# A change to a kernel

A Trainium2 kernel in raw Bass. Each change is traced through the code before it is run; then its result is given, and at the end why.

## The inputs

From the reference program:

~~~python
D_MODEL = 1024
BATCH = 1
SEQ = 256
DEPTH = 1
DEC_BATCH = 1
DEC_SEQ = 512
PAST_LEN = 128
GRID_W = 64
D_MIX = D_MODEL
D_ATTN = D_MIX // 2
D_CONV = D_MIX - D_ATTN
HEAD_DIM = 64
N_HEADS = D_ATTN // HEAD_DIM
NA_ROWS_MAX = 8
NA_COLS = 16
CONV_WIDTH = 31
N_GROUPS = 4
EXPERTS_PER_GROUP = 8
N_EXPERTS = N_GROUPS * EXPERTS_PER_GROUP
TOP_K = 2
D_EXPERT = D_MODEL // 2
MOE_BLOCK = 128
EPS = 1e-6
D_IN = 3 * D_ATTN + 2 * D_CONV
kernel_name = 'hymba_natten_conformer_hmoe_encoder'
_drawn_inputs = setup_inputs
def setup_inputs(seed: int = 0) -> dict:
    key = jax.random.key(seed)
    ks = jax.random.split(key, 24)
    f32 = jnp.float32
    nrm = lambda k, s, sc: jax.random.normal(k, s, f32) * sc
    return {
        'x_prompt': nrm(ks[0], (BATCH, SEQ, D_MODEL), 1.0),
        'x_sample': nrm(ks[1], (DEC_BATCH, DEC_SEQ, D_MODEL), 1.0),
        'norm1_g': 1.0 + nrm(ks[2], (DEPTH, D_MODEL), 0.02),
        'w_in': nrm(ks[3], (DEPTH, D_MODEL, D_IN), D_MODEL ** -0.5),
        'rpb': nrm(ks[4], (DEPTH, N_HEADS, 2 * NA_ROWS_MAX - 1, 2 * NA_COLS - 1), 0.1),
        'attn_out_g': 1.0 + nrm(ks[5], (DEPTH, D_ATTN), 0.02),
        'conv_w': nrm(ks[6], (DEPTH, CONV_WIDTH, D_CONV), CONV_WIDTH ** -0.5),
        'conv_b': nrm(ks[7], (DEPTH, D_CONV), 0.02),
        'conv_ln_g': 1.0 + nrm(ks[8], (DEPTH, D_CONV), 0.02),
        'conv_ln_b': nrm(ks[9], (DEPTH, D_CONV), 0.02),
        'conv_out_g': 1.0 + nrm(ks[10], (DEPTH, D_CONV), 0.02),
        'w_out': nrm(ks[11], (DEPTH, D_MIX, D_MODEL), D_MIX ** -0.5),
        'norm2_g': 1.0 + nrm(ks[12], (DEPTH, D_MODEL), 0.02),
        'w_group': nrm(ks[13], (DEPTH, D_MODEL, N_GROUPS), D_MODEL ** -0.5),
        'b_group': nrm(ks[14], (DEPTH, N_GROUPS), 0.01),
        'w_expert': nrm(ks[15], (DEPTH, N_GROUPS, D_MODEL, EXPERTS_PER_GROUP), D_MODEL ** -0.5),
        'b_expert': nrm(ks[16], (DEPTH, N_GROUPS, EXPERTS_PER_GROUP), 0.01),
        'w_e_gate': nrm(ks[17], (DEPTH, N_EXPERTS, D_MODEL, D_EXPERT), D_MODEL ** -0.5),
        'w_e_up': nrm(ks[18], (DEPTH, N_EXPERTS, D_MODEL, D_EXPERT), D_MODEL ** -0.5),
        'w_e_down': nrm(ks[19], (DEPTH, N_EXPERTS, D_EXPERT, D_MODEL), D_EXPERT ** -0.5),
        'final_g': 1.0 + nrm(ks[20], (D_MODEL,), 0.02),
    }
def setup_inputs(seed=0):
    import zlib
    import numpy as np
    out = dict(_drawn_inputs(seed))
    spreads = {}
    factors = {'conv_ln_g': 2.76,
     'conv_out_g': 2.671,
     'b_group': 15.766,
     'b_expert': 15.764,
     'final_g': 8.711,
     'attn_out_g': 4.898,
     'conv_ln_b': 5.516,
     'norm2_g': 3.916}
    for name, (base, spread) in spreads.items():
        noise = np.random.default_rng([zlib.crc32(name.encode()), seed]).standard_normal(out[name].shape)
        drawn = base * np.exp(spread * noise) if base else spread * noise
        out[name] = __import__('jax').numpy.asarray(drawn.astype(out[name].dtype))
    for name, factor in factors.items():
        out[name] = (out[name] * factor).astype(out[name].dtype)
    return out
~~~

## The kernel

This version passes the check below. Parts that the changes do not touch are left out, as marked.

~~~python
from contextlib import ExitStack
import numpy as np
import concourse.bass as bass
from concourse import mybir
ALU = mybir.AluOpType
ACT = mybir.ActivationFunctionType
F32 = mybir.dt.float32
F32R = mybir.dt.float32r
I32 = mybir.dt.int32
U32 = mybir.dt.uint32
AX = mybir.AxisListType
P = 128
D = 1024
KD = D // P
GRID = 64
LS, LP = 512, 256
T = LS + LP
NT = T // P
NTS = LS // P
SAMPLE, PROMPT = slice(0, LS), slice(LS, T)
RS, RP = LS // GRID, LP // GRID
H, DH = 8, 64
# ... lines 23 to 25 left out
HALO = TAPS // 2
# ... lines 27 to 36 left out
G, EG = 4, 8
# ... lines 38 to 40 left out
BLK = 64
MAXB = 2 * T // BLK + E
NR = G + E
# ... lines 44 to 48 left out
NB = MAXB + 2
# ... lines 50 to 53 left out
VARIANTS = [(RS, 16, 0, 0, 32), (RS, 16, 16, 8, 32), (RS, 16, 48, 32, 32), (RP, 32, 0, 0, 64), (RP, 32, 32, 0, 64)]
NV = len(VARIANTS)
VARIANT_OF = [0, 1, 1, 2, 3, 4]
KEY_COLUMNS_AT = [0, 8, 24, 32]
# ... lines 58 to 60 left out
STRIP_AT = [sum(STRIP_SIZE[:i]) for i in range(NV)]
STRIPS = sum(STRIP_SIZE)
# ... lines 63 to 73 stand in the diff
X_BACK = (0, 1, 3, 4, 2, 5)
W_OUT_FROM, W_OUT_AT = (0, 1, 1, 0), (0, 2, 1, 0)
# ... lines 76 to 78 left out
OUT_BANK = [(0, 1, 5)[s % 3] if s < HALF else (7, 2, 3)[s % 3] for s in range(len(OUT))]
# ... lines 80 to 82 left out
def run_column(run):
    (kind, i), sub = CHUNKS[run // 2], run % 2
    if kind == "conv":
        return 3 * DA + P * i + (0 if sub else D - DA)
    if kind == "qk":
# ... lines 88 to 118 stand in the diff
        work[name] = (COST[name[0]] if cost is None else cost, {d for d in after if d is not None})
    def in_line(name, after, cost=None, line=None):
        key = line or name[0]
        add(name, list(after) + [before.get(key)], cost)
        before[key] = name
    groups = list(GROUP_AT)
    for n, (c, g) in enumerate(groups):
        kind, i = CHUNKS[c]
        for q in range(parts_of(c, g)):
            after = []
# ... lines 129 to 138 stand in the diff
        elif kind == "conv":
            in_line(("out", c, g), [done] + ([("glu", CHUNKS.index(("conv", i - 1)), 2 + g)] if i else []), (0.5, 0.3)[g % 2])
        elif kind == "qk":
# ... lines 142 to 144 left out
    last_group = ("win", len(CHUNKS) - 1, 3, 1)
    for run in range(RUNS):
        if run >= 2:
            in_line(("load", run), [("lo", run - 2)])
# ... lines 149 to 154 stand in the diff
    for h in range(H):
        in_line(("rawl", h), [("raws",)] if h < 4 else [("sh", NT * (h // 2 - 1) - 1)])
        in_line(("bias", h), [("rawl", h)])
    for i in range(JC):
        c = CHUNKS.index(("conv", i))
        for k, (what, _) in enumerate(FIR):
# ... lines 161 to 214 left out
    for s, (n, t) in enumerate(OUT):
        after = [("wlo", n)]
# ... lines 217 to 224 left out
        in_line(("px", s), [("po", s)] + ([("rootc",)] if s == 0 else [("roota",)] if s == HALF else [])
                + ([("xload", X_BACK.index(t) // 4)] if n == 0 else []))
        if n == OUT_CHUNKS - 1:
            in_line(("sq2", t), [("px", s)] + ([("tch", t - 1)] if t == NT - 1 else []))
            in_line(("root2", t), [("sq2", t)])
# ... lines 230 to 243 stand in the diff
def plan():
    work = parts()
    number = {name: n for n, name in enumerate(work)}
    missing = {name: len(after) for name, (_, after) in work.items()}
    followers = {}
    for name, (_, after) in work.items():
        for d in after:
# ... lines 251 to 257 stand in the diff
        ready[engine][name] = at
    for name in work:
        if not missing[name]:
            release(name)
    while len(order) < len(work):
        now, engine = min((max(free[e], min(waiting.values())), e) for e, waiting in ready.items() if waiting)
# ... lines 264 to 276 left out
                release(other)
    return order
# ... lines 279 to 285 stand in the diff
GROUP_AT = accumulation_groups()
ORDER = plan()
ZERO_AFTER = {k: n for n, k in enumerate([k for k in GROUP_AT if k[0] >= ZERO_FROM][:ZERO_TILES])}
# ... lines 289 to 303 left out
def run_freed(run):
    c, sub = divmod(run, 2)
    return GROUP_AT[c, NT - 1 if CHUNKS[c][0] == "v" else 2 * sub + 1] + 1
def encoder(nc, x_prompt, x_sample, norm1, w_in, rpb, vectors, w_out, norm2, router_w, router_b,
            w_gate, w_up, w_down, final_g, y_prompt, y_sample):
    strips = nc.dram_tensor("strips", (H, STRIPS), F32, kind="Internal").ap()
    h_rows = nc.dram_tensor("h_rows", (2 * T, D // 2), F32, kind="Internal").ap()
    results = nc.dram_tensor("results", (4 * T, D // 2), F32, kind="Internal").ap()
    h_whole, results_whole = (a.rearrange("(r s) d -> r (s d)", s=2) for a in (h_rows, results))
    def rows_of(x_p, x_s, t):
        if t < NTS:
            n = P // RS
            return x_s[0].rearrange("(r c) d -> c r d", c=GRID)[n * t:n * t + n]
        n = P // RP
        return x_p[0].rearrange("(r c) d -> c r d", c=GRID)[n * (t - NTS):n * (t - NTS) + n]
    with ExitStack() as ctx:
        def sb(name, shape, dt=F32):
            return ctx.enter_context(nc.sbuf_tensor(name, shape, dt))
        def sem(name):
            return ctx.enter_context(nc.semaphore(name))
# ... lines 324 to 352 left out
        with ExitStack() as middle:
            conv_hi = middle.enter_context(nc.sbuf_tensor("conv_hi", [P, JC, T], F32R))[:]
            middle.enter_context(nc.sbuf_tensor("between", [P, 2 * ZW + FW - JC * T], F32))
            conv_lo = middle.enter_context(nc.sbuf_tensor("conv_lo", [P, JC, T], F32R))[:]
# ... lines 357 to 369 left out
        bias = mid[:, o:].rearrange("p (b v n) -> p b v n", b=4, v=NV)
        n1 = mid[:, o + 2 * NV * 256:o + 2 * NV * 256 + D]
        attn_sq = mid[:, o:o + 3 * T].rearrange("p (b n) -> p b n", b=3)
        h2 = mid[:, 0:NT * D].rearrange("p (t d) -> p t d", t=NT)
        x2T = mid[:, NT * D:NT * D + 2 * D].rearrange("p (b k n) -> p b k n", b=2, k=KD)
# ... lines 375 to 380 left out
        taken_at = [(slot2_gu if t < 4 else slot2_dn)[:, 2 * (t % 4) * D:2 * (t % 4 + 1) * D].rearrange("p (j d) -> p j d", j=2)
                    for t in range(NT)]
        FH = F // 2
# ... lines 384 to 396 left out
        sig = scr[:, 2048:2048 + T]
        n2 = sb("n2", [P, D])
# ... lines 399 to 404 stand in the diff
        n2_column = sb("n2_column", [P, KD])
        ident = sb("ident", [P, P])
        tri = sb("tri", [P, P])
        ones = sb("ones", [P, P])
# ... lines 409 to 414 left out
        ssc = sb("ssc", [P, NT]); rc = sb("rc", [P, NT])
# ... lines 416 to 436 left out
        before = after(SLOTS8 * E)
# ... lines 438 to 449 left out
        lane = sb("lane", [P, P]); tile_at = sb("tile_at", [P, NT]); block_row = sb("block_row", [P, NB]); token = sb("token", [P, 2 * NT])
# ... lines 451 to 465 left out
        gate_of = [sb(f"gate_of{q}", [P, 1]) for q in range(2)]
# ... lines 467 to 475 stand in the diff
        hhi_done = sem("hhi_done")
# ... lines 477 to 479 left out
        win_done = sem("win_done")
        copy_done = sem("copy_done")
        sig_ready, z_done, conv_done = sem("sig_ready"), sem("z_done"), sem("conv_done")
        bias_ready, zero_out, ssc_ready = sem("bias_ready"), sem("zero_out"), sem("ssc_ready")
# ... lines 484 to 490 left out
        mean_done, xc_done, xsq_done, var_done, ssl_ready, rootl, rows_done, zn_done, silu_done = (
            sem("mean_done"), sem("xc_done"), sem("xsq_done"), sem("var_done"), sem("ssl_ready"), sem("rootl"),
            sem("rows_done"), sem("zn_done"), sem("silu_done"))
        asq_added, xsq_added, csq_added = sem("asq_added"), sem("xsq_added"), sem("csq_added")
        csq_done, ssc_done, ssa_done, rootc, roota = (
            sem("csq_done"), sem("ssc_done"), sem("ssa_done"), sem("rootc"), sem("roota"))
        ahi_done, a_done, chi_done, c_done = sem("ahi_done"), sem("a_done"), sem("chi_done"), sem("c_done")
        ohi_done, osplit_done = sem("ohi_done"), sem("osplit_done")
# ... lines 499 to 507 stand in the diff
        up_in = [[sem(f"up_in{s}{q}") for q in range(2)] for s in range(SLOTS)]
# ... lines 509 to 513 left out
        xb_copied = sem("xb_copied")
# ... lines 515 to 521 stand in the diff
        sqf, rootf, fin_done, out_done = sem("sqf"), sem("rootf"), sem("fin_done"), sem("out_done")
        block = ctx.enter_context(nc.Block())
        def columns(g):
            return g // 2, (slice(LS, T) if g % 2 else slice(0, LS)), (LP if g % 2 else LS)
# ... lines 526 to 531 left out
        def in_rows(a, t):
            return a.rearrange("p (r c) -> p r c", r=RS if t < NTS else RP)
        def logits(pe, t):
# ... lines 535 to 544 stand in the diff
                if run >= 2:
                    sp.wait_ge(split_done, run - 1)
# ... lines 547 to 556 stand in the diff
            load_win(3)
            sp.dma_start(wr[:], router_w.rearrange("p (k n) -> p k n", k=KD)).then_inc(small_in, 16)
            sp.dma_start(n2_column[:], bass.AP(norm2.tensor, 0, [[1, P], [P, KD]]), allow_slow_non_contiguous=True).then_inc(small_in, 16)
            sp.dma_start(br[:], bass.AP(router_b.tensor, 0, [[0, P], [1, NR]])).then_inc(small_in, 16)
            sp.dma_start(n2[:], bass.AP(norm2.tensor, 0, [[0, P], [1, D]])).then_inc(norms_in, 16)
            def load_raw(h):
                for v, (R, nq, q0, k0, nk) in enumerate(VARIANTS):
                    src = bass.AP(strips.tensor, h * STRIPS + STRIP_AT[v] + (R - 1) * nk,
                                  [[STRIP_ROWS[v] * nk, nq], [-nk, R], [1, R * nk]])
                    sp.dma_start(bias[:, h % 4, v, :], src).then_inc(raw_in[h % 4], 16)
            def load_w_out(n):
                freed, count = ((split_done, RUNS), (win_done, len(GROUP_AT)), (osplit_done, 2), (osplit_done, 1))[n]
                sp.wait_ge(freed, count)
                part, cols = n // 2, slice(n % 2 * OUT_COLS, (n % 2 + 1) * OUT_COLS)
# ... lines 571 to 577 stand in the diff
                elif what == "raws":
# ... lines 579 to 599 left out
            def load(e, landed, to, w, ks):
# ... lines 601 to 605 left out
            def load_some(e, s, first, end):
                for l in list(in_order(s))[first:end]:
                    load(e, *l)
# ... lines 609 to 625 left out
            for l in early[0]:
                load(0, *l)
# ... lines 628 to 645 stand in the diff
                    load_expert(i, s)
# ... lines 647 to 649 left out
            rest = sp.value_load(table[0:1, 3 * E + 1:3 * E + 2], min_val=2, max_val=3)
            sp.wait_ge(y_out[1], 16 * (pairs + 2))
# ... lines 652 to 658 stand in the diff
            sp.wait_ge(out_done, 16 * NT)
        @block.gpsimd
        def _(pool):
            n_link = [0]
            def link(ins):
                n_link[0] += 1
                ins.then_inc(pch, 1)
                pool.wait_ge(pch, n_link[0])
# ... lines 667 to 673 left out
            nc.gpsimd.memset(ones[:], 1.0).then_inc(consts, 1)
# ... lines 675 to 739 left out
            def load_rows(b, q):
                nc.gpsimd.tensor_copy(idx_of[q][:], row_idx[:, bass.ds(b, 1)]).then_inc(idx_copied, 1)
# ... lines 742 to 744 left out
            def fetch(q):
                pool.indirect_dma_start(
                    out=xb2[q], out_offset=None, in_=h_rows,
                    in_offset=bass.IndirectOffsetOnAxis(ap=idx_of[q][:], axis=0),
                    bounds_check=2 * T - 1, oob_is_err=False).then_inc(xb_in[q], 16)
            def gate_column(b, q):
                nc.gpsimd.tensor_copy(gate_of[q][:], row_gates[:, bass.ds(b, 1)]).then_inc(gate_copied, 1)
            def store_rows(b, q):
                pool.wait_ge(y_evac, b + 2)
                pool.sem_inc(pool_passed, 1)
                nc.gpsimd.tensor_copy(to_of[q][:], idx[:, bass.ds(b, 1)]).then_inc(to_copied, 1)
                pool.wait_ge(to_copied, b + 1)
                pool.sem_inc(pool_passed, 1)
                pool.indirect_dma_start(
# ... lines 759 to 765 stand in the diff
            pool.wait_ge(table_ready, 1)
            pairs = pool.value_load(table[0:1, 3 * E:3 * E + 1], min_val=(E - 7) // 2, max_val=MAXPAIRS)
            rest = pool.value_load(table[0:1, 3 * E + 1:3 * E + 2], min_val=2, max_val=3)
# ... lines 769 to 801 left out
            nc.gpsimd.tensor_copy(late_token[:], row_tokens[:, bass.ds(2 * pairs + rest + 4, 1)]).then_inc(late_copied, 1)
            store_rows(2 * pairs + rest + 3, 0)
            pool.wait_ge(gate_copied, 2 * pairs + rest + 5)
            pool.sem_inc(pool_passed, 1)
            pool.wait_ge(y_out[1], 16 * (pairs + 2))
            pool.wait_ge(y_out[0], 16 * (pairs + rest + 2))
# ... lines 808 to 813 left out
        def _(pe):
            pe.wait_ge(consts, CONSTS)
            def turn_h(t):
# ... lines 817 to 819 left out
                for k in range(KD):
# ... lines 821 to 828 stand in the diff
                if q == 0:
# ... lines 830 to 835 left out
                if n == 0:
                    pe.wait_ge(h_ready, 2 * q + 2)
                    some = slice(2 * P * q, 2 * P * (q + 1))
                    for k in range(KD):
                        for m, (hi_w, hi_h) in enumerate(HI_LO):
                            mm = pe.matmul(ps[:, 0, some], w_split[:, 0, hi_w, k, :], hT[:, k // 4, hi_h, k % 4, some],
                                           start=(k == 0 and m == 0), stop=(k == KD - 1 and m == 2))
                for k in range(q * KD // parts, (q + 1) * KD // parts) if n else ():
                    for m, (hi_w, hi_h) in enumerate(HI_LO):
                        flags = dict(start=(k == 0 and m == 0), stop=(k == KD - 1 and m == 2))
                        if kind == "v":
                            mm = pe.matmul(ps[:, n % 2, 0:2 * P], hT[:, k // 4, hi_h, k % 4, g * P:(g + 1) * P],
                                           split_of(2 * c)[:, :, hi_w, k, :], **flags)
                        else:
                            sub, cols, size = columns(g)
                            mm = pe.matmul(ps[:, n % 2, 0:size], w_split[:, sub, hi_w, k, :], hT[:, k // 4, hi_h, k % 4, cols], **flags)
# ... lines 852 to 938 left out
            def out(g, second):
# ... lines 940 to 957 left out
                for k in range(second * JC // 2, (second + 1) * JC // 2):
                    for m, (hi_w, hi_m) in enumerate(HI_LO):
                        half = mT[:, 1, hi_m] if part else (conv_hi, conv_lo)[hi_m]
                        mm = pe.matmul(ps[:, OUT_BANK[g], :], half[:, k, t * P:(t + 1) * P],
                                       wo_split[W_OUT_AT[n]][:, hi_w, k, :],
                                       start=(k == 0 and m == 0), stop=(k == JC - 1 and m == 2))
                if second:
                    mm.then_inc(wout_done, 1)
            def turn_x2(t):
                pe.wait_ge(x2_done, OUT.index((OUT_CHUNKS - 1, t)) + 1)
# ... lines 968 to 970 left out
                for k in range(KD):
# ... lines 972 to 980 stand in the diff
                elif what == "ht":
                    turn_h(*a)
                elif what == "sc":
# ... lines 984 to 998 left out
                elif what == "rows":
                    pe.wait_ge(rootl, 1)
# ... lines 1001 to 1008 left out
                elif what == "po":
                    out(*a, 1)
                elif what == "tnh":
# ... lines 1012 to 1017 stand in the diff
            n = SLOTS8 * E - 1
            pe.matmul(ps[:, 0, 0:n], ones[:], before[:, 0:n], start=True, stop=False)
# ... lines 1020 to 1022 left out
            pe.matmul(ps[0:E, 1, 0:1], behind, ones[0:E, 0:1], start=True, stop=True).then_inc(order_ps, 1)
# ... lines 1024 to 1028 left out
            pe.matmul(ps[:, 1, E:2 * E], column[:, 2:3].to_broadcast([E, P]), ident[0:E, 0:E], start=True, stop=True).then_inc(order_ps, 1)
            pe.matmul(ps[:, 3, E:2 * E], token[0:E, 0:1].to_broadcast([E, P]), at_place, start=True, stop=True).then_inc(order_ps, 1)
            stay_busy(14)
            for a in range(2 * NT):
                if a % NT == 0:
                    pe.wait_ge(onehot_ready, a // NT + 1)
                for half in range(2):
                    mm = pe.matmul(ps[half * BLK:(half + 1) * BLK, 5, 0:NB], row_hot[:, a, :], block_hot[:, a, :],
# ... lines 1037 to 1040 left out
            for a in range(2 * NT):
                for half in range(2):
                    mm = pe.matmul(ps[half * BLK:(half + 1) * BLK, 2, 0:NB], row_hot[:, a, :], block_hot[:, a, :],
# ... lines 1044 to 1114 left out
            for t in range(NT):
# ... lines 1116 to 1118 left out
                for half in range(2):
                    own = slice(half * BLK, (half + 1) * BLK)
# ... lines 1121 to 1127 stand in the diff
                        mm = pe.matmul(ps[:, 6 * (t % 2) + half, :], ident[:], taken_at[t][:, j, cols],
                                       start=False, stop=(j == stored[-1]))
                mm.then_inc(late_done, 1)
        @block.scalar
# ... lines 1132 to 1163 stand in the diff
                h, v = divmod(n, NV)
                R, nq, q0, k0, nk = VARIANTS[v]
                first_row = RPBROWS // 2 - (R - 1)
# ... lines 1167 to 1171 left out
            def take_out(c, g):
                kind, i = CHUNKS[c]
                n = GROUP_AT[c, g]
                act.wait_ge(win_done, n + 1)
                if kind == "conv":
                    _, cols, size = columns(g)
# ... lines 1178 to 1180 left out
                elif kind == "qk":
                    sub, cols, size = columns(g)
# ... lines 1183 to 1249 left out
            def hi_of_w_out(n):
                act.wait_ge(wout_in[W_OUT_FROM[n]], 16 * (1 + n // 2))
                if n < 2:
                    act.wait_ge(win_done, len(GROUP_AT) - 2 * (1 - n))
# ... lines 1254 to 1258 left out
                nc.scalar.activation(wo_split[W_OUT_AT[n]][:, 0], wo_raw[W_OUT_FROM[n]], ACT.Copy).then_inc(ohi_done, 1)
            def squares_of_x2(t):
                act.wait_ge(x2_done, OUT.index((OUT_CHUNKS - 1, t)) + 1)
                if t >= 1:
                    act.wait_ge(sq2, t)
                nc.scalar.activation(junk, x[:, t, :], ACT.Square, accum_out=ss2[:, t:t + 1]).then_inc(sq2, 1)
# ... lines 1265 to 1275 stand in the diff
                elif what == "hi":
                    hi_of_run(*a)
# ... lines 1278 to 1297 left out
                elif what == "whi":
                    hi_of_w_out(*a)
                elif what == "sq2":
# ... lines 1301 to 1306 stand in the diff
            nc.scalar.activation(ex[:], dd[:], ACT.Exp).then_inc(ex_ready, 1)
            nc.scalar.activation(silu_first[:], half_neg[:, 0:1], ACT.Silu)
            act.wait_ge(gates_ps, 1)
            nc.scalar.activation(row_gates[:], ps[:, 2, 0:NB], ACT.Copy).then_inc(y_evac, 1)
            act.wait_ge(idx_ps, 1)
            nc.scalar.activation(row_tokens[:], ps[:, 5, 0:NB], ACT.Copy).then_inc(tokens_out, 1)
            act.wait_ge(table_ready, 1)
            pairs = act.value_load(table[0:1, 3 * E:3 * E + 1], min_val=(E - 7) // 2, max_val=MAXPAIRS)
            rest = act.value_load(table[0:1, 3 * E + 1:3 * E + 2], min_val=2, max_val=3)
            def expert_block(b, q, stored, evacuated=y_evac):
# ... lines 1317 to 1320 left out
                nc.scalar.activation(hbT[:, 0:KF // 2, :].rearrange("p k n -> p (k n)"), ps[:, 5, 0:KF // 2 * BLK],
                                     ACT.Copy).then_inc(ht_ready[0], 1)
# ... lines 1323 to 1341 left out
            for t in range(NT):
# ... lines 1343 to 1345 left out
                nc.scalar.activation(taken_at[t][:, 1, :], x[:, t, :], ACT.Square, accum_out=ssf[:, t:t + 1]).then_inc(sqf, 1)
        @block.vector
        def _(dve):
            n_link = [0]
            def link(ins):
                n_link[0] += 1
                ins.then_inc(dch, 1)
# ... lines 1353 to 1359 stand in the diff
                    dve.wait_ge(xps, t - 1)
                nc.vector.scalar_tensor_tensor(xs[:, t % 2, :], x[:, t, :], r1[:, t:t + 1], n1,
                                               ALU.mult, ALU.mult).then_inc(xs_ready, 1)
            def lo_of_h(t):
                dve.wait_ge(hhi_done, t + 1)
                src = ps[:, 2 + 2 * (t % 3):4 + 2 * (t % 3), :].rearrange("p a (k n) -> p a k n", n=P)
                cols = slice(t * P, (t + 1) * P)
                nc.vector.tensor_tensor(hT[:, :, 1, :, cols], src, fp32(hT[:, :, 0, :, cols]), ALU.subtract).then_inc(h_ready, 1)
            def lo_of_run(run):
# ... lines 1369 to 1385 stand in the diff
            weights = vec[:, V_CW:V_CW + JC * TAPS].rearrange("p (j k) -> p j k", j=JC)
            link(nc.vector.tensor_tensor(tap_sums, weights[:, :, 0:2 * ODDS:2], weights[:, :, 1:2 * ODDS:2], ALU.add))
            def glu(c, g):
                _, i = CHUNKS[c]
# ... lines 1390 to 1392 left out
                dve.wait_ge(win_done, GROUP_AT[c, g] + 1)
                dve.wait_ge(sig_ready, m + 1)
                first, R, n, cols = ((LS + HALO + 1) // 2, RP, LP, slice(LS, T)) if g % 2 else (0, RS, LS, slice(0, LS))
# ... lines 1396 to 1402 stand in the diff
                if h == 0:
# ... lines 1404 to 1409 left out
            def tap(j, step):
# ... lines 1411 to 1422 left out
                def to_columns(q, g):
                    R, n, at = ((RS, LS, 0), (RP, LP, LS))[g]
                    return conv_out[:, j, at:at + n].rearrange("p (c q r) -> p q r c", q=2, r=R)[:, q]
                def in_sequence(a, g):
                    R, n, at = ((RS, LS // 2, 0), (RP, LP // 2, (LS + HALO + 1) // 2))[g]
# ... lines 1428 to 1494 left out
            def added_squares(first, squares, done, j, ready):
# ... lines 1496 to 1498 left out
                nc.vector.tensor_tensor(first, first, squares, ALU.add).then_inc(ready, 1)
            def normed(j, some, rows):
                dve.wait_ge(xsq_done, j + 1)
                dve.wait_ge(rows_done, rows)
# ... lines 1503 to 1509 left out
            def with_product(g):
                n, t = OUT[g]
                r, cols = (ra if n // 2 else rc), slice(n % 2 * OUT_COLS, (n % 2 + 1) * OUT_COLS)
                if g == 0:
                    dve.wait_ge(rootc, 1)
# ... lines 1515 to 1521 stand in the diff
                nc.vector.scalar_tensor_tensor(x[:, t, cols], ps[:, OUT_BANK[g], :], r[:, t:t + 1], x[:, t, cols],
                                               ALU.mult, ALU.add).then_inc(x2_done, 1)
            def second_norm(t):
# ... lines 1525 to 1530 stand in the diff
                                               x[:, t, :].rearrange("n (p k) -> n p k", k=KD), r2[:, t:t + 1],
                                               n2[:].rearrange("n (p k) -> n p k", k=KD), ALU.mult, ALU.mult).then_inc(h2_ready, 1)
# ... lines 1533 to 1682 left out
            rest = dve.value_load(table[0:1, 3 * E + 1:3 * E + 2], min_val=2, max_val=3)
# ... lines 1684 to 1696 left out
            def expert_block(b, next_q, landed):
                hidden(b)
# ... lines 1699 to 1705 stand in the diff
            dve.wait_ge(gates_ps, 1)
# ... lines 1707 to 1783 left out
~~~

## The check

Each version is built for the chip and then run in the instruction-level simulator with its race detector on. The run must end, and the outputs must be finite and agree with the reference within bounds. A version can fail by a data race, a semaphore race, a deadlock, NaN or inf, wrong values, a read of memory that it has not written, or a refusal by the build. The simulator fills memory that was never written with NaN and refuses most reads of bytes that still belong to an earlier tile. The race detector takes semaphore waits and drains, with what follows from them, as order. Queue order serves between TensorE's matmuls and transposes, except in the row-tile case below; on another engine it does not order a compute instruction's write after an earlier compute instruction's read, whatever the distance. It also counts as data races, when nothing orders them, two engines on one PSUM bank and 32-partition quadrant, reads included; two matmuls from different row tiles of one tiling mode into one bank and quadrant; and two Pool instructions in which different Q7 cores both read or both write the same 16 partitions, the cores being counted from each operand's start partition. A wait on an engine's compute instruction covers its earlier compute instructions. Most reads of SBUF or PSUM bytes last written under another tensor's name are refused, padding included.

## Change 1, to the kernel above

~~~diff
--- before.py
+++ after.py
@@ -63,11 +63,12 @@
 V_CW, V_CB = 0, JC * TAPS
 V_LG, V_LB, V_GO = V_CB + JC, V_CB + 2 * JC, V_CB + 3 * JC
 NVEC = V_GO + KD
-CHUNKS = [('conv', 0), ('conv', 1), ('v', 0), ('v', 1), ('conv', 2), ('conv', 3), ('qk', 0), ('qk', 1), ('qk', 2), ('qk', 3)]
+CHUNKS = [("conv", 0), ("conv", 1), ("v", 0), ("v", 1), ("conv", 2), ("qk", 0), ("conv", 3), ("qk", 1), ("qk", 2), ("qk", 3)]
 RUNS = 2 * len(CHUNKS)
 PAIRS = H // 2
 ASLOTS = PAIRS * NT
-EARLY_RUNS = tuple(2 * CHUNKS.index(("v", 1)) + sub for sub in range(2))
+EARLY_RUNS = tuple(2 * CHUNKS.index(("v", i)) + sub for i in range(2) for sub in range(2))
+ON_SYNC = 4
 ZERO_FROM, ZERO_TILES = 4, 2 * NT
 OUT_COLS = 512
 OUT_CHUNKS = 2 * D // OUT_COLS
@@ -88,31 +89,31 @@
         return P * i + DA * sub
     return 2 * DA + 2 * P * i + P * sub
 HI_LO = [(0, 0), (0, 1), (1, 0)]
+FIRST_GROUPS = (0, 2, 1, 3)
 def groups_of(c):
     return NT if CHUNKS[c][0] == "v" else 4
 def parts_of(c, g):
     return 4 if CHUNKS[c][0] != "v" and g % 2 == 0 and (c, g) != (0, 0) else 2
-COST = dict(part=1.42, narrow=1.47, first=2.93, ht=2.0, sc=0.65, tn=0.45, va=0.6, inv=1.42, mean=0.95, meanb=1.9, var=1.45, rows=1.0, rowsb=0.6, ssc=1.45, asum=1.45,
-            poa=1.42, po=1.43, tnh=0.95, lgt=1.87,
+COST = dict(part=1.42, narrow=1.47, first=2.93, ht=1.05, sc=0.65, tn=0.45, va=0.6, inv=1.42, mean=0.95, meanb=1.9, var=1.45, rows=1.0, rowsb=0.6, ssc=1.45, asum=1.45,
+            poa=1.42, po=1.43, tnh=0.95, lgt=0.95, lgo=0.3, lgc=0.5,
             lo=1.24, bias=1.5, sh=1.05, rinv=0.2, norm=1.05, alo=1.03, wlo=2.3, xc=0.62, xcb=0.36, rstd=0.2,
             zn=0.62, znb=0.36, clo=1.02, sscc=0.2, ssac=0.2, aad=0.98, vad=0.98, cad=0.98, px=0.78, h2=2.07,
             hi=1.07, strip=0.84, ex=2.05, tc=0.62, vo=0.95, ahi=0.92, asq=0.84, sqx=0.84, silu=1.03, chi=0.95, csq=0.84, whi=1.95,
             sq2=1.27, tch=1.02, rootl=1.6, roota=1.6, rootc=1.6, root2=0.9, load=4.7, rawl=5.0, wload=4.5, xload=6.0, raws=0.1)
-ENGINES = dict(PE="win ht sc tn va inv mean meanb var rows rowsb ssc asum poa po tnh lgt",
-               DVE="glu lo tap bias sh rinv norm alo wlo xc xcb rstd zn znb clo aad vad cad sscc ssac px h2",
-               ACT="out hi strip ex tc vo ahi asq sqx silu chi csq whi sq2 tch",
+ENGINES = dict(PE="win ht sc tn va inv mean meanb var rows rowsb ssc asum poa po tnh lgt lgo",
+               DVE="glu lo rest tap bias sh rinv norm alo wlo xc xcb rstd zn znb clo aad vad cad sscc ssac px h2",
+               ACT="out hi strip ex tc vo ahi asq sqx silu chi csq whi sq2 tch lgc",
                POOL="rootl roota rootc root2", DMA="load rawl wload xload raws")
 ENGINE = {what: engine for engine, names in ENGINES.items() for what in names.split()}
-FIRST = dict(win=22, ht=26, sc=8, tn=5, va=14, inv=6, mean=16, meanb=16, var=19, rows=2, rowsb=18, ssc=0, asum=19, poa=23, po=23, tnh=-5, lgt=26,
-             glu=15, lo=1, tap=22, bias=7, sh=14, rinv=13, norm=1, alo=10, wlo=22, xc=4, xcb=3, rstd=21, zn=4, znb=18, clo=5, aad=0, vad=4, cad=17, sscc=13, ssac=7, px=19, h2=-2,
-             out=-2, hi=1, strip=40, ex=21, tc=19, vo=6, ahi=28, asq=22, sqx=-1, silu=2, chi=23, csq=3, whi=11, sq2=14, tch=16,
-             rootl=1, roota=16, rootc=17, root2=4,
-             load=0, rawl=1, wload=13, xload=3, raws=0)
+FIRST = dict(win=50, ht=1, sc=10, tn=8, va=8, inv=7, mean=15, meanb=3, var=2, rows=0, rowsb=0, ssc=3, asum=6, poa=45, po=45, tnh=20, lgt=2, lgo=0,
+             glu=0, lo=1, rest=-9, tap=60, bias=20, sh=5, rinv=4, norm=4, alo=12, wlo=2, xc=4, xcb=4, rstd=0, zn=4, znb=4, clo=1, sscc=0, ssac=2, aad=9, vad=4, cad=3, px=0, h2=2,
+             out=0, hi=1, strip=40, ex=5, tc=3, vo=2, ahi=12, asq=14, sqx=4, silu=0, chi=0, csq=4, whi=3, sq2=1, tch=0, lgc=0,
+             rootl=0, roota=0, rootc=0, root2=0, load=0, rawl=1, wload=2, xload=3, raws=0)
 BEHIND = {("tnh", t): 46 for t in (3, 4)}
 TURN_BANK = (4, 0, 4, 0, 4, 2)
 TABLE = dict(ex="exp", silu="silu")
-FIRST_LO = (0.0, 8.5)
-HANDOVER, LANDING, PATIENCE, SWITCH = 0.13, 2.0, dict(PE=0.1, DVE=0.1, ACT=0.1), 1.3
+FIRST_LO, REST_LO = (0.0, 4.9), 3.7
+HANDOVER, LANDING, PATIENCE, SWITCH = 0.13, 2.0, dict(DVE=0.25), 1.3
 def parts():
     work, before = {}, {}
     def add(name, after, cost=None):
@@ -129,10 +130,10 @@
             if q == 0:
                 after += [("lo", 2 * c), ("lo", 2 * c + 1)] if kind == "v" else [("lo", 2 * c + g // 2)]
                 after += [taker(*groups[n - 2])] if n >= 2 else []
+                after += [("rest",)] if (c, g) == (0, 1) else []
             in_line(("win", c, g, q), after, COST["first" if n == 0 else "narrow" if kind == "v" or g % 2 else "part"], "win")
-            if n == 0 and q == 0:
-                for t in range(NTS, NT):
-                    in_line(("ht", t), [], line="win")
+            if n == 0:
+                in_line(("ht", NTS + q), [], line="win")
         done = ("win", c, g, parts_of(c, g) - 1)
         if kind == "conv" and g >= 2:
             in_line(("glu", c, g), [done, ("out", c, g - 2)] + ([("tap", i - 2, LAST_STEP)] if i >= 2 else []), (0.95, 0.55)[g % 2])
@@ -149,6 +150,8 @@
             old = run_before(run)
             in_line(("hi", run), [("load", run)] + ([last_part(old)] if old is not None else []))
         in_line(("lo", run), [("hi", run)] if run >= 2 else [], None if run >= 2 else FIRST_LO[run])
+        if run == 1:
+            add(("rest",), [("lo", 1)], REST_LO)
     for n in range(H * NV):
         in_line(("strip", n), [])
     add(("raws",), [("strip", H * NV - 1)])
@@ -230,14 +233,15 @@
             in_line(("h2", t), [("root2", t)])
             in_line(("tnh", t), [("px", s)] + ([("tch", t - 2)] if t >= 2 and TURN_BANK[t] == TURN_BANK[t - 2] else []))
             in_line(("tch", t), [("tnh", t)] + ([("lgt", t - 2)] if t >= 2 else []))
-            in_line(("lgt", t), [("tch", t)])
+            in_line(("lgt", t), [("tch", t)] + ([("lgc", t - 1)] if t else [("h2", 0)]))
+            in_line(("lgc", t), [("lgt", t)] + ([("lgo", t - 2)] if t >= 2 else []))
+            in_line(("lgo", t), [("lgc", t)])
     return work
 def taker(c, g):
     return ("glu" if CHUNKS[c][0] == "conv" and g >= 2 else "out", c, g)
 def run_before(run):
-    if run in EARLY_RUNS or run < 2:
-        return None
-    return run - 4 if run - 2 in EARLY_RUNS else run - 2
+    same = [r for r in range(run % 2, run, 2) if (r in EARLY_RUNS) == (run in EARLY_RUNS)]
+    return same[-1] if same else None
 def last_part(run):
     c, sub = divmod(run, 2)
     return ("win", c, NT - 1, 1) if CHUNKS[c][0] == "v" else ("win", c, 2 * sub + 1, 1)
@@ -251,7 +255,7 @@
             followers.setdefault(d, []).append(name)
     ready, free, over, order, table = {e: {} for e in ENGINES}, dict.fromkeys(ENGINES, 0.0), {}, [], None
     def release(name):
-        engine, at = ENGINE[name[0]], 8.0 if name[0] == "strip" else 0.0
+        engine, at = ENGINE[name[0]], 8.8 if name[0] == "strip" else 0.0
         for d in work[name][1]:
             other = ENGINE[d[0]]
             at = max(at, over[d] + (LANDING if other == "DMA" else 0.0) + (HANDOVER if other != engine else 0.0))
@@ -279,7 +283,7 @@
 def accumulation_groups():
     at, n = {}, 0
     for c in range(len(CHUNKS)):
-        for g in range(groups_of(c)):
+        for g in range(groups_of(c)) if c else FIRST_GROUPS:
             at[c, g] = n
             n += 1
     return at
@@ -399,6 +403,8 @@
         fin_g = n2[:]
         spare = sb("spare", [P, D])
         xb = spare[:, 0:HD]
+        parts_T = spare[:, 0:2 * P].rearrange("p (b n) -> p b n", b=2)
+        both_halves = spare[:, 2 * P:2 * P + NR]
         vec = sb("vec", [P, NVEC])
         wr = sb("wr", [P, KD, NR])
         br = sb("br", [P, NR])
@@ -467,9 +473,9 @@
         even = sb("even", [1, MAXPAIRS]); cnt2 = sb("cnt2", [1, 2])
         table = sb("table", [1, 4 * E + 2], I32)
         ps = ctx.enter_context(nc.psum_tensor("ps", [P, 8, 512], F32))
-        x_in = [sem(f"x_in{t}") for t in range(NT)]
+        tile_in = [sem(f"tile_in{t}") for t in range(NT)]
         vec_in, small_in, norms_in = sem("vec_in"), sem("small_in"), sem("norms_in")
-        n1_in = sem("n1_in")
+        n1_in, n1_spread = sem("n1_in"), sem("n1_spread")
         win_in = [sem(f"win_in{b}") for b in range(2)]
         wout_in = [sem(f"wout_in{b}") for b in range(2)]
         hi_done, split_done = sem("hi_done"), sem("split_done")
@@ -499,9 +505,11 @@
         wout_done, x2_done = sem("wout_done"), sem("x2_done")
         sq2, root2, h2_ready, x2t_done, x2t_ready, lg_done = (
             sem("sq2"), sem("root2"), sem("h2_ready"), sem("x2t_done"), sem("x2t_ready"), sem("lg_done"))
+        part_done, part_copied = sem("part_done"), sem("part_copied")
         gd_ready, ge_ready, order_ready, order_ps, dd_ready, ex_ready, dest_ready, table_ready = (
             sem("gd_ready"), sem("ge_ready"), sem("order_ready"), sem("order_ps"), sem("dd_ready"), sem("ex_ready"),
             sem("dest_ready"), sem("table_ready"))
+        last_h2_out = sem("last_h2_out")
         h2_out, onehot_ready, idx_ps, idx_ready, idx_copied = (
             sem("h2_out"), sem("onehot_ready"), sem("idx_ps"), sem("idx_ready"), sem("idx_copied"))
         gate_in = [[sem(f"gate_in{s}{q}") for q in range(2)] for s in range(SLOTS)]
@@ -515,7 +523,6 @@
         gu_done, sg_ready, hb_ready, ht_ps, ht_ready = (
             [sem(f"{what}{h}") for h in range(2)] for what in ("gu_done", "sg_ready", "hb_ready", "ht_ps", "ht_ready"))
         pe_passed, pool_passed, gu_half = sem("pe_passed"), sem("pool_passed"), sem("gu_half")
-        taken_in = [sem(f"taken_in{t}") for t in range(NT)]
         stored_added, xf_done = sem("stored_added"), sem("xf_done")
         tokens_out, late_copied, late_ready, late_y, late_done = (
             sem("tokens_out"), sem("late_copied"), sem("late_ready"), sem("late_y"), sem("late_done"))
@@ -535,10 +542,15 @@
             pe.wait_ge(x2t_ready, t + 1)
             if t == 0:
                 pe.wait_ge(h2_ready, 1)
+            if t:
+                pe.wait_ge(part_copied, 2 * t)
             for k in range(KD):
-                mm = pe.matmul(ps[:, 6, t * NR:(t + 1) * NR], x2T[:, t % 2, k, :], wr[:, k, :],
-                               start=(k == 0), stop=(k == KD - 1))
-            mm.then_inc(lg_done, 1)
+                half = slice(64 * (k % 2), 64 * (k % 2) + NR)
+                mm = pe.matmul(ps[half, 6, 256:256 + P], wr[:, k, :], x2T[:, t % 2, k, :], start=(k < 2), stop=(k >= KD - 2))
+            mm.then_inc(part_done, 1)
+        def logits_by_token(pe, t):
+            pe.wait_ge(part_copied, 2 * t + 2)
+            pe.matmul(ps[:, 6, t * NR:(t + 1) * NR], parts_T[:, t % 2, :], both_halves, start=True, stop=True).then_inc(lg_done, 1)
         @block.sync
         def _(sp):
             def load_win(run):
@@ -547,10 +559,10 @@
                 col = run_column(run)
                 sp.dma_start(w_raw[:, run % 2], w_in[0, :, col:col + P].rearrange("(k p) n -> p k n", p=P)
                              ).then_inc(win_in[run % 2], 16)
-            sp.dma_start(x[:, 0, :], rows_of(x_prompt, x_sample, 0)).then_inc(x_in[0], 16)
-            sp.dma_start(n1, bass.AP(norm1.tensor, 0, [[0, P], [1, D]])).then_inc(n1_in, 16)
-            sp.dma_start(x[:, 3, :], rows_of(x_prompt, x_sample, 3)).then_inc(x_in[3], 16)
-            load_win(0)
+            for t in range(NT):
+                sp.dma_start(x[:, t, :], rows_of(x_prompt, x_sample, t)).then_inc(tile_in[t], 16)
+                if t == NTS - 1:
+                    load_win(0)
             load_win(1)
             sp.dma_start(vec[:], vectors).then_inc(vec_in, 16)
             load_win(2)
@@ -571,7 +583,7 @@
                 sp.dma_start(wo_raw[W_OUT_FROM[n]], w_out[0, (1 - part) * DA:(2 - part) * DA, cols].rearrange(
                     "(k p) n -> p k n", p=P)).then_inc(wout_in[W_OUT_FROM[n]], 16)
             def load_x(t):
-                sp.dma_start(x[:, t, :], rows_of(x_prompt, x_sample, t)).then_inc(x_in[t], 16)
+                sp.dma_start(x[:, t, :], rows_of(x_prompt, x_sample, t)).then_inc(tile_in[t], 16)
             for what, *a in ORDER:
                 if what == "load" and a[0] >= 4:
                     load_win(*a)
@@ -628,18 +640,18 @@
             sp.wait_ge(osplit_done, OUT_CHUNKS)
             for l in early[1]:
                 load(1, *l)
-            for t in range(NT):
+            for t in range(ON_SYNC):
                 sp.wait_ge(h2_ready, t + 1)
                 sp.dma_start(h_whole[t * P:(t + 1) * P, :], h2[:, t, :]).then_inc(h2_out, 16)
+            sp.wait_ge(h2_out, 16 * ON_SYNC)
+            load_some(2, 2, 4, 6)
             sp.wait_ge(wout_done, NT * OUT_CHUNKS)
             for e in range(2):
                 for l in pieces[e]:
                     if l not in early[e]:
                         load(e, *l)
+            sp.wait_ge(h2_ready, NT)
             sp.dma_start(fin_g, bass.AP(final_g.tensor, 0, [[0, P], [1, D]])).then_inc(norms_in, 16)
-            sp.wait_ge(h2_out, 16 * NT)
-            sp.wait_ge(x2t_done, NT)
-            load_some(2, 2, 4, 6)
             sp.wait_ge(table_ready, 1)
             with sp.Fori(1, E // SLOTS) as i:
                 for s in range(SLOTS):
@@ -652,7 +664,7 @@
             sp.wait_ge(y_out[0], 16 * (pairs + rest + 2))
             for t in range(NT):
                 for j in range(2):
-                    sp.dma_start(taken_at[t][:, j, :], results_whole[j * T + t * P:j * T + (t + 1) * P, :]).then_inc(taken_in[t], 16)
+                    sp.dma_start(taken_at[t][:, j, :], results_whole[j * T + t * P:j * T + (t + 1) * P, :]).then_inc(tile_in[t], 16)
             for t in range(NT):
                 sp.wait_ge(fin_done, t + 1)
                 sp.dma_start(rows_of(y_prompt, y_sample, t), x[:, t, :]).then_inc(out_done, 16)
@@ -759,7 +771,8 @@
                     out=results, out_offset=bass.IndirectOffsetOnAxis(ap=to_of[q][:], axis=0), in_=yb2[q], in_offset=None,
                     bounds_check=4 * T - 1, oob_is_err=False).then_inc(y_out[q], 16)
             pool.wait_ge(zero_out, 16 * ZERO_TILES)
-            pool.wait_ge(h2_out, 16 * NT)
+            pool.wait_ge(h2_out, 16 * ON_SYNC)
+            pool.wait_ge(last_h2_out, 16 * (NT - ON_SYNC))
             for q in range(2):
                 pool.wait_ge(idx_ready, q + 1)
                 fetch(q)
@@ -821,8 +834,18 @@
                     mm = pe.transpose(ps[:, 2 + 2 * (t % 3) + k // 4, (k % 4) * P:(k % 4 + 1) * P],
                                       xs[:, t % 2, k * P:(k + 1) * P], ident[:])
                 mm.then_inc(xps, 1)
+            def stay_busy(products):
+                for _ in range(products):
+                    pe.matmul(ps[:, 7, 0:P], ident[:], lane[:], start=True, stop=True)
+            pe.wait_ge(n1_in, 16)
+            for half in range(2):
+                mm = pe.matmul(ps[:, half, :], ones[0:1, :], n1[0:1, half * 512:(half + 1) * 512], start=True, stop=True)
+            mm.then_inc(n1_spread, 1)
+            stay_busy(18)
             for t in range(NTS):
                 turn_h(t)
+                if t < 2:
+                    stay_busy(4)
             def win(c, g, q):
                 kind, i = CHUNKS[c]
                 n, parts = GROUP_AT[c, g], parts_of(c, g)
@@ -972,9 +995,6 @@
                     mm = pe.transpose(ps[:, bank + k // 4, (k % 4) * P:(k % 4 + 1) * P],
                                       x[:, t, k * P:(k + 1) * P], ident[:])
                 mm.then_inc(x2t_done, 1)
-            def stay_busy(products):
-                for _ in range(products):
-                    pe.matmul(ps[:, 7, 0:P], ident[:], lane[:], start=True, stop=True)
             for what, *a in ORDER:
                 if what == "win":
                     win(*a)
@@ -1012,6 +1032,8 @@
                     turn_x2(*a)
                 elif what == "lgt":
                     logits(pe, *a)
+                elif what == "lgo":
+                    logits_by_token(pe, *a)
             pe.wait_ge(x2_done, len(OUT))
             stay_busy(26)
             pe.wait_ge(order_ready, 1)
@@ -1121,7 +1143,7 @@
                     mm = pe.matmul(ps[:, 6 * (t % 2) + half, :], late_hot[own, t, :], yb2[1][own, :],
                                    start=True, stop=(not stored))
                 if stored:
-                    pe.wait_ge(taken_in[t], 32)
+                    pe.wait_ge(tile_in[t], 64)
                 for j in stored:
                     for half in range(2):
                         cols = slice(half * 512, (half + 1) * 512)
@@ -1132,32 +1154,33 @@
         def _(act):
             def hi_of_run(run):
                 act.wait_ge(win_in[run % 2], 16 * (run // 2 + 1))
-                if run in EARLY_RUNS:
+                if run_before(run) is not None:
+                    act.wait_ge(win_done, run_freed(run_before(run)))
+                elif run in EARLY_RUNS:
                     act.wait_ge(win_done, 1)
-                elif run >= 2:
-                    act.wait_ge(win_done, run_freed(run_before(run)))
                 nc.scalar.activation(split_of(run)[:, run % 2, 0], w_raw[:, run % 2], ACT.Copy).then_inc(hi_done, 1)
             def hi_of_h(t):
                 act.wait_ge(xps, t + 1)
                 src = ps[:, 2 + 2 * (t % 3):4 + 2 * (t % 3), :].rearrange("p a (k n) -> p a k n", n=P)
                 nc.scalar.activation(hT[:, :, 0, :, t * P:(t + 1) * P], src, ACT.Copy).then_inc(hhi_done, 1)
             def squares_of_x(t):
-                act.wait_ge(x_in[t], 16)
+                act.wait_ge(tile_in[t], 16)
                 if t >= 1:
                     act.wait_ge(sq1, t)
                 nc.scalar.activation(junk, x[:, t, :], ACT.Square, accum_out=ss1[:, t:t + 1]).then_inc(sq1, 1)
-            for t in (1, 2, 4, 5):
-                act.dma_start(x[:, t, :], rows_of(x_prompt, x_sample, t)).then_inc(x_in[t], 16)
-            for t in range(NTS):
-                squares_of_x(t)
+            act.dma_start(n1[0:1, :], bass.AP(norm1.tensor, 0, [[D, 1], [1, D]])).then_inc(n1_in, 16)
+            squares_of_x(0)
+            squares_of_x(1)
             hi_of_h(0)
+            squares_of_x(2)
             hi_of_h(1)
+            squares_of_x(3)
             hi_of_run(0)
             hi_of_h(2)
             squares_of_x(4)
             hi_of_h(3)
+            hi_of_run(1)
             squares_of_x(5)
-            hi_of_run(1)
             hi_of_h(4)
             hi_of_h(5)
             def write_strip(n):
@@ -1265,11 +1288,17 @@
             def turned_x2(t):
                 act.wait_ge(x2t_done, t + 1)
                 if t >= 2:
-                    act.wait_ge(lg_done, t - 1)
+                    act.wait_ge(part_done, t - 1)
                 bank = TURN_BANK[t]
                 nc.scalar.activation(x2T[:, t % 2, :, :].rearrange("p k n -> p (k n)"),
                                      ps[:, bank:bank + 2, :].rearrange("p a b -> p (a b)"),
                                      ACT.Copy).then_inc(x2t_ready, 1)
+            def parts_out(t):
+                act.wait_ge(part_done, t + 1)
+                if t >= 2:
+                    act.wait_ge(lg_done, t - 1)
+                for half in (slice(0, NR), slice(64, 64 + NR)):
+                    nc.scalar.activation(parts_T[half, t % 2, :], ps[half, 6, 256:256 + P], ACT.Copy).then_inc(part_copied, 1)
             for what, *a in ORDER:
                 if what == "out":
                     take_out(*a)
@@ -1301,6 +1330,11 @@
                     squares_of_x2(*a)
                 elif what == "tch":
                     turned_x2(*a)
+                elif what == "lgc":
+                    parts_out(*a)
+            for t in range(ON_SYNC, NT):
+                act.wait_ge(h2_ready, t + 1)
+                act.dma_start(h_whole[t * P:(t + 1) * P, :], h2[:, t, :]).then_inc(last_h2_out, 16)
             act.wait_ge(gd_ready, 1)
             nc.scalar.activation(ge[:], gd[:], ACT.Exp).then_inc(ge_ready, 1)
             act.wait_ge(dd_ready, 1)
@@ -1353,7 +1387,8 @@
                 dve.wait_ge(dch, n_link[0])
             nc.vector.memset(zpad, 0.0)
             link(nc.vector.memset(spare[:], 0.0))
-            dve.wait_ge(n1_in, 16)
+            dve.wait_ge(n1_spread, 1)
+            link(nc.vector.tensor_copy(n1, ps[:, 0:2, :].rearrange("p a b -> p (a b)")))
             def scaled(t):
                 dve.wait_ge(root1, t + 1)
                 if t >= 2:
@@ -1369,17 +1404,18 @@
                 dve.wait_ge(hi_done, run + 1)
                 hi, lo = split_of(run)[:, run % 2, 0], split_of(run)[:, run % 2, 1]
                 nc.vector.tensor_tensor(lo, w_raw[:, run % 2], fp32(hi), ALU.subtract).then_inc(split_done, 1)
-            for t in range(3):
-                scaled(t)
+            scaled(0)
+            scaled(1)
             lo_of_h(0)
+            scaled(2)
+            lo_of_h(1)
             scaled(3)
-            lo_of_h(1)
             lo_of_run(0)
             lo_of_h(2)
             scaled(4)
             lo_of_h(3)
+            lo_of_run(1)
             scaled(5)
-            lo_of_run(1)
             lo_of_h(4)
             lo_of_h(5)
             dve.wait_ge(vec_in, 16)
@@ -1396,7 +1432,7 @@
                 first += HALO // 2
                 phases = zpad[:, i % 2, :].rearrange("p (q n) -> p q n", q=2)[:, :, first:first + n // 2]
                 nc.vector.tensor_tensor(phases.rearrange("p q (r c) -> p c q r", r=R),
-                                        ps[:, g % 2, 0:n].rearrange("p (c q r) -> p c q r", q=2, r=R),
+                                        ps[:, GROUP_AT[c, g] % 2, 0:n].rearrange("p (c q r) -> p c q r", q=2, r=R),
                                         sig[:, cols].rearrange("p (c q r) -> p c q r", q=2, r=R), ALU.mult).then_inc(z_done, 1)
             def bias_of(h):
                 b = h % 4
@@ -1515,7 +1551,7 @@
                 if g == HALF:
                     dve.wait_ge(roota, 1)
                 if n == 0:
-                    dve.wait_ge(x_in[t], 32)
+                    dve.wait_ge(tile_in[t], 32)
                 dve.wait_ge(wout_done, g + 1)
                 if n >= 2:
                     dve.wait_ge(x2_done, OUT.index((n - 2, t)) + 1)
@@ -1525,6 +1561,9 @@
                 if t == 0:
                     dve.wait_ge(norms_in, 16)
                     dve.wait_ge(small_in, 48)
+                    dve.wait_ge(zero_out, 16 * ZERO_TILES)
+                    link(nc.vector.memset(parts_T, 0.0))
+                    link(nc.vector.tensor_tensor(both_halves, ident[:, 0:NR], ident[:, 64:64 + NR], ALU.add))
                     link(nc.vector.tensor_tensor(wr[:], wr[:], n2_column[:].unsqueeze(2).to_broadcast([P, KD, NR]), ALU.mult))
                 dve.wait_ge(root2, t + 1)
                 nc.vector.scalar_tensor_tensor(h2[:, t, :].rearrange("n (k p) -> n p k", k=KD),
@@ -1699,7 +1738,7 @@
                 rows_in(b + 1)
                 copy_rows(b + 2, next_q, landed)
             def with_stored(t, j):
-                dve.wait_ge(taken_in[t], 32)
+                dve.wait_ge(tile_in[t], 64)
                 if j:
                     dve.wait_ge(stored_added, BY_VECTOR.index((t, 0)) + 1)
                 nc.vector.tensor_tensor(x[:, t, :], x[:, t, :], taken_at[t][:, j, :], ALU.add).then_inc(stored_added, 1)
~~~

### Trace

1. Hunks in order.
 - CHUNKS is reordered, EARLY_RUNS becomes four runs, and ON_SYNC = 4 appears.
 - FIRST_GROUPS is (0, 2, 1, 3). COST, ENGINES, FIRST and PATIENCE are retuned, with new work `rest`, `lgc`, `lgo`.
 - `parts`, `run_before` and `accumulation_groups` follow.
 - `parts_T` and `both_halves` are views of `spare`.
 - `x_in` and `taken_in` merge into `tile_in`. New semaphores are `n1_spread`, `part_done`, `part_copied`, `last_h2_out`.
 - `logits` writes bank 6, columns 256:384, in two partition halves. `logits_by_token` writes columns t*36.
 - SP: loads x in order, stores h2 tiles 0 to 3 only, moves `load_some(2, 2, 4, 6)` up and drops the `x2t_done` wait.
 - Pool: waits on both h2 semaphores.
 - PE: spreads n1 through banks 0 and 1 and runs `stay_busy` early on bank 7.
 - ACT and DVE: new prologue order, `parts_out`, two h2 stores on ACT, `GROUP_AT % 2` in `glu`, 64 on `tile_in`.

2. n1. ACT loads `n1[0:1, :]`. PE waits `n1_in` 16, multiplies `ones[0:1, :]` by two 512-column halves into banks 0 and 1, each with its own start, and increments `n1_spread`. DVE waits for that, copies banks 0:2 into n1 and links. `ones` is behind `pe.wait_ge(consts, CONSTS)` if CONSTS counts its increment. Could the first group overwrite bank 0 under the copy? `pe.wait_ge(h_ready, 2 * q + 2)` needs `lo_of_h(1)`, which follows the linked copy on DVE. Closed.

3. `stay_busy` early. It writes bank 7; turn_h uses 2 + 2*(t%3), so t = 2 uses banks 6 and 7. The fillers run only after t = 0 and 1, ahead of turn 2 on PE, and the ACT read waits `xps` 3, after them all. It reads `lane`. Whether `lane` is written before the `consts` increments lies in omitted Pool lines, so this stays a risk, not a finding.

4. Prologue deadlock.
 - ACT: sq0, sq1, h0, sq2, h1, sq3, run0, h2, sq4, h3, run1, sq5, h4, h5.
 - DVE: s0, s1, lo0, s2, lo1, s3, lorun0, lo2, s4, lo3, lorun1, s5, lo4, lo5.
 - s2 needs sq2, which ACT issues after h0 (`xps` 1, turn 0). s4 needs sq4 after h2 (`xps` 3, turn 2, needing s2). PE part q = 1 needs `h_ready` 4 = lo3, which needs turn 3 only. Turn 4 sits after q = 0 and turn 5 after q = 1; lo4 and lo5 wait on them last.
 No cycle appears.

5. Turn 5 now follows the last part of group 0, so `win_done` 1 no longer covers it. Does `act.wait_ge(win_done, 1)` for run 4 leave xs or banks exposed? ACT reaches run 4 only after `hi_of_h(5)`, which waited `xps` 6. That wait covers turn 5.

6. Runs. v chunks are c = 2 and 3, so EARLY_RUNS = (4, 5, 6, 7). `run_before(4)` finds no early run, giving None and the wait of 1. `run_before(6)` = 4, waiting for all six groups of c = 2. `run_before(2)` = 0, freed at GROUP_AT[0, 1] + 1 = 3, which covers groups n = 0 and 2, both readers of run 0. `run_before(8)` = 2. Every reuse has a wait after its last reader.

7. Group order. (0,2) is n = 1, bank 1; (0,1) is n = 2, bank 0. `glu` now uses `GROUP_AT[c, g] % 2`, hence bank 1 for (0,2). `take_out` defines `n = GROUP_AT[c, g]`; its bank operand and PE's release waits are omitted. Other chunks have 4 or 6 groups, so their parity is unchanged.

8. `tile_in[t]`: 16 from the first load, 16 from `load_x`, 32 from two stored rows. Waits are 16, 32, 64. The last pair is issued after SP has waited `h_ready`-dependent work including `h2_ready` NT, whose producers waited 32. So no early wait can be met by other increments.

9. Logits. NR = 36. k even goes to partitions 0:36, k odd to 64:100; `start=(k < 2)` begins each half once and `stop` ends each once. The halves are in different quadrants, so one start does not clear the other's bits, as the Trainium skill's PSUM page gives the zero region as bank times written quadrants. All rows are used, so no row-tile clash. 256 + 128 fits the bank and 6*36 = 216 stays below 256.

10. `parts_T` and `both_halves`. DVE waits `zero_out` 16*12 before clearing the zero source, then links. ACT's first copy waits `part_done` 1, whose matmuls wait `h2_ready` 1, after those links. Unwritten rows 36:64 and 100:128 are thus zero. `both_halves` has a one at p = n and at p = 64 + n, so the product sums both halves. Double-buffer reuse: t = 2 waits `lg_done` 1, which is `lgo` 0.

11. Bank 6 between ACT and PE. `lgt(t)` waits `part_copied` 2t, and `lgo(t)` waits 2t + 2. Can `lgo(t-1)` be queued behind `lgt(t)` and write the bank while ACT copies part t? Then `part_done` t + 1 would not cover it. Both become ready from `lgc(t-1)`. `BEHIND` gives tnh 46 against po 45, implying smaller FIRST goes first; lgo = 0 and lgt = 2, and PE has no patience entry. So `lgo(t-1)` should precede `lgt(t)` for t = 1, 3, 5, and `part_done` covers it. The picking lines are omitted.

12. h2. SP stores four tiles, waits `h2_out` 64, and loads slot 2's pieces 4:6. Their address is omitted; four tiles of D equal a 512 by 1024 down weight, which fits ON_SYNC. Tiles 4 and 5 go on ACT; Pool waits 64 and 32. `fin_g` over n2 waits `h2_ready` NT. The remaining expert loads now wait only for four h2 tiles plus all `wout_done`; whether any overlaps `junk` is not visible.

13. PATIENCE lost PE and ACT, yet POOL and DMA never had entries, so the lookup must tolerate absence. `rest` is named in ENGINES, FIRST and given a cost.

14. No printed line leads to a fault. The riskiest access is ACT's copy of bank 6 beside `logits_by_token`, closed by planner order and `act.wait_ge(part_done, t + 1)`. Second are the early read of `lane` and the earlier weight loads, whose deciding lines are omitted. The forecast is a pass.

Verdict before the run: it passes the check (chance of passing: 66 in 100).

### Result

The version passed the check.

## Why change 1 passed

A near version failed with a data race:

~~~text
RaceCondition: Single-core race (core 0)
WRITE(n2) without proper synchronization with prior op READ(n2) which is DVE instruction #444, but this WRITE is only synchronized with DVE instructions through #441. The current op is SDMA packets on HWDGE queue of SP (qSPDynamicHW) engines 0,1,2,3,4,5,6,7,8,9,10,11,12,13,14,15 (#103 on engine 0).
[cut]
~~~

From that version to this one:

~~~diff
--- before.py
+++ after.py
@@ -651,4 +651,5 @@
                     if l not in early[e]:
                         load(e, *l)
+            sp.wait_ge(h2_ready, NT)
             sp.dma_start(fin_g, bass.AP(final_g.tensor, 0, [[0, P], [1, D]])).then_inc(norms_in, 16)
             sp.wait_ge(table_ready, 1)
~~~

`fin_g = n2[:]`, so SP's load of `final_g` writes the buffer that `second_norm` reads as `n2[:]` on DVE, once per tile, each instruction incrementing `h2_ready`.

In the kernel before the change, SP's store loop over `NT` tiles waited `sp.wait_ge(h2_ready, t + 1)` six times ahead of this load, so all six reads were over. The change cuts that loop to `range(ON_SYNC)`, four tiles, and gives tiles 4 and 5 to ACT. ACT's waits order nothing on SP's queue. `sp.wait_ge(wout_done, NT * OUT_CHUNKS)` covers products that precede the last tiles' normalisation, not the normalisation itself.

The added `sp.wait_ge(h2_ready, NT)` stands directly before the load and restores the order. Without that line, the near version's only difference, the run reported `WRITE(n2)` from SP's queue against a `READ(n2)` by DVE instruction #444, with the write synchronized only through #441. Instruction #444 is likely the normalisation of one of the last tiles; the message does not name the tile.

The deciding rule is the checker's: waits make order between a DMA write and an engine's earlier read. The SBUF skill page keeps DMA and engine ports separate, so nothing there would hold the write back on a chip either; that case is not run.

The trace in hindsight. Step 12 decided it in one clause, "`fin_g` over n2 waits `h2_ready` NT", without noting that the removed trips had supplied that wait. Step 14 ranked bank 6 as riskiest instead.

Step 3 is false in "The fillers run only after t = 0 and 1": `stay_busy(18)` also runs before `turn_h(0)`; all still precede turn 2. Step 11 is too narrow in "for t = 1, 3, 5": `lgc` at t waits at most for `lgo` t - 2, so the question holds for every t from 1 to 5.

Step 11's priority order was a guess about unprinted planner lines; steps 3 and 12 left `lane` and the expert loads open on omitted lines. The pass settles these three for the simulator.

To carry over. When part of a loop of DMA stores moves to another engine's queue, list the waits that its removed trips gave to later instructions on the old queue, and check each later load that reuses a buffer, here `fin_g` over `n2`, for its own wait on the last reader.
